# A change to a kernel

A Trainium2 kernel in raw Bass. Each change is traced through the code before it is run; then its result is given, and at the end why.

## The inputs

From the reference program:

~~~python
D_MODEL = 2048
BATCH = 1
SEQ = 256
DEPTH = 2
CHUNK = 64
N_MIXERS = 2
N_FOX = (DEPTH + 1) // 2
N_RWKV = DEPTH // 2
FOX_HEADS = 16
FOX_HEAD_DIM = D_MODEL // FOX_HEADS
Q_BLOCK = 128
RWKV_HEAD_DIM = 64
RWKV_HEADS = D_MODEL // RWKV_HEAD_DIM
DECAY_LORA = 96
AAA_LORA = 96
GATE_LORA = 256
D_FF = 5632
CONV_WIDTH = 3
NORM_EPS = 1e-6
GN_EPS = 64e-5
kernel_name = "hybrid_fox_rwkv7_convffn_adaln"
_drawn_inputs = setup_inputs
def setup_inputs(seed: int = 0) -> dict:
    key = jax.random.key(seed)
    ks = jax.random.split(key, 32)
    D, F, H, N = D_MODEL, D_FF, FOX_HEADS, RWKV_HEAD_DIM
    nrm = lambda k, shape, s: jax.random.normal(k, shape, jnp.float32) * s
    return {
        "x": nrm(ks[0], (BATCH, SEQ, D), 1.0),
        "c": nrm(ks[1], (BATCH, D), 1.0),
        "mod_w": nrm(ks[2], (DEPTH, D, 6 * D), 0.5 * D ** -0.5),
        "mod_b": nrm(ks[3], (DEPTH, 6 * D), 0.01),
        "norm_g": 1.0 + nrm(ks[4], (DEPTH, 4, D), 0.05),
        "fox_w_in": nrm(ks[5], (N_FOX, D, 3 * D + H), D ** -0.5),
        "fox_b_f": jax.random.uniform(ks[6], (N_FOX, H), jnp.float32, 1.0, 5.0),
        "fox_w_out": nrm(ks[7], (N_FOX, D, D), D ** -0.5),
        "rwkv_mu": jax.random.uniform(ks[8], (N_RWKV, 6, D), jnp.float32),
        "rwkv_w0": jax.random.uniform(ks[9], (N_RWKV, D), jnp.float32, -6.0, -1.0),
        "rwkv_w1": nrm(ks[10], (N_RWKV, D, DECAY_LORA), D ** -0.5),
        "rwkv_w2": nrm(ks[11], (N_RWKV, DECAY_LORA, D), 0.1 * DECAY_LORA ** -0.5),
        "rwkv_a0": nrm(ks[12], (N_RWKV, D), 0.1),
        "rwkv_a1": nrm(ks[13], (N_RWKV, D, AAA_LORA), D ** -0.5),
        "rwkv_a2": nrm(ks[14], (N_RWKV, AAA_LORA, D), 0.1 * AAA_LORA ** -0.5),
        "rwkv_g1": nrm(ks[15], (N_RWKV, D, GATE_LORA), D ** -0.5),
        "rwkv_g2": nrm(ks[16], (N_RWKV, GATE_LORA, D), GATE_LORA ** -0.5),
        "rwkv_k_k": 0.85 + nrm(ks[17], (N_RWKV, D), 0.05),
        "rwkv_k_a": 1.0 + nrm(ks[18], (N_RWKV, D), 0.05),
        "rwkv_r_k": nrm(ks[19], (N_RWKV, RWKV_HEADS, N), 0.1),
        "rwkv_w_r": nrm(ks[20], (N_RWKV, D, D), D ** -0.5),
        "rwkv_w_k": nrm(ks[21], (N_RWKV, D, D), D ** -0.5),
        "rwkv_w_v": nrm(ks[22], (N_RWKV, D, D), D ** -0.5),
        "rwkv_w_o": nrm(ks[23], (N_RWKV, D, D), D ** -0.5),
        "rwkv_gn_w": 1.0 + nrm(ks[24], (N_RWKV, D), 0.05),
        "rwkv_gn_b": nrm(ks[25], (N_RWKV, D), 0.01),
        "ffn_w_in": nrm(ks[26], (DEPTH, D, 2 * F), D ** -0.5),
        "ffn_conv_w": nrm(ks[27], (DEPTH, CONV_WIDTH, 2 * F), CONV_WIDTH ** -0.5),
        "ffn_conv_b": nrm(ks[28], (DEPTH, 2 * F), 0.01),
        "ffn_w_out": nrm(ks[29], (DEPTH, F, D), F ** -0.5),
    }
def setup_inputs(seed=0):
    import zlib
    import numpy as np
    out = dict(_drawn_inputs(seed))
    spreads = {}
    factors = {'rwkv_w1': 8.0,
     'rwkv_w2': 8.0,
     'rwkv_a0': 4.289,
     'rwkv_a1': 4.235,
     'rwkv_a2': 4.248,
     'rwkv_gn_w': 4.083,
     'rwkv_gn_b': 8.0,
     'ffn_conv_b': 8.0}
    for name, (base, spread) in spreads.items():
        noise = np.random.default_rng([zlib.crc32(name.encode()), seed]).standard_normal(out[name].shape)
        drawn = base * np.exp(spread * noise) if base else spread * noise
        out[name] = __import__('jax').numpy.asarray(drawn.astype(out[name].dtype))
    for name, factor in factors.items():
        out[name] = (out[name] * factor).astype(out[name].dtype)
    return out
~~~

## The kernel

This version passes the check below. Parts that the changes do not touch are left out, as marked.

~~~python
import math
from contextlib import ExitStack
import numpy as np
import concourse.bass as bass
from concourse import mybir
F32 = mybir.dt.float32
F32R = mybir.dt.float32r
I32 = mybir.dt.int32
ALU = mybir.AluOpType
ACT = mybir.ActivationFunctionType
AX_X = mybir.AxisListType.X
ds = bass.ds
P = 128
D = 2048
S = 256
FF = 5632
KT = D // P
FT = FF // P
TT = S // P
SLAB = 256
NSLAB = D // SLAB
HEADS = 16
GATE_ROWS = 48
# ... lines 24 to 30 stand in the diff
DECAY_RATE = -math.exp(-0.5)
UP_ITERS = FF // SLAB
# ... lines 33 to 39 left out
C_CONVW = 544
C_CONVB = C_CONVW + 6 * 2 * FT
C_ALL = C_CONVB + 2 * 2 * FT
MODT = 96
# ... lines 44 to 50 left out
LEVELS = 6
# ... lines 52 to 69 left out
        lower = (h // m == q // m + 1) & ((q // m) % 2 == 0)
        upper = (q // m == h // m + 1) & ((h // m) % 2 == 0)
# ... lines 72 to 78 left out
    def __init__(self, iters, pattern, early=0, gemv=0):
# ... lines 80 to 82 left out
        self.iters, self.pattern = iters, pattern
# ... lines 84 to 101 left out
    def raw(self, k):
        ring, n = self.place[k]
        return ring * NR + (self.ring0[ring] + n) % NR
# ... lines 105 to 123 left out
    def __init__(self, sem, names, first=""):
        self.sem, self.names, self.first, self.next = sem, names.split(), first.split(), 0
        assert len(set(self.names + self.first)) == len(self.names + self.first), names
    def inc(self, name):
        n = self.next - len(self.first)
        due = self.first[self.next] if n < 0 else self.names[n % len(self.names)]
        assert due == name, (due, name)
        self.next += 1
        return self.sem, 1
    def at(self, name, i=0):
        if name in self.first:
            return self.sem, self.first.index(name) + 1
        return self.sem, i * len(self.names) + (len(self.first) + self.names.index(name) + 1)
# ... lines 137 to 148 left out
def trunk(nc, a, out):
# ... lines 150 to 160 left out
    ph_rkv = [None] + [Phase(4, "W" * 8, early=3) for _ in range(2)]
    ph_chunk = Phase(8, "m" * (KT // 2), gemv=1)
    ph_rwkv_out = Phase(2, "WWWW" + spread(12, KT, "M"), early=4)
    ph_up[1] = Phase(UP_ITERS, "W" * 8, early=4)
    ph_down[1] = Phase(2, "WWWW" + spread(4 * DOWN_PIECES - 4, KT), early=4)
# ... lines 166 to 173 stand in the diff
            return ctx.enter_context(nc.semaphore(name))
        top = nc.sbuf_usable_end
        base = (nc.sbuf_base + 31) // 32 * 32
        O_X = base
        O_XS = O_X + 4 * KT * S
        O_RAW = O_XS + 8 * KT * S
        O_HI = O_RAW + NR * 4096
        O_LO = O_HI + NH * 4096
        O_ACT = O_LO + NH * 4096
        O_SMALL = O_ACT + 8 * FT * S
        def at(name, offset, shape, dt=F32):
            n = 4
            for s in shape[1:]:
                n *= s
            return nc.alloc_sbuf_tensor_at(name, shape, dt, offset=offset), offset + n
        def take(region, name, shape, dt=F32):
            region[0] = (region[0] + 31) // 32 * 32
            t, region[0] = at(name, region[0], shape, dt)
            assert region[0] <= region[1], (name, region)
            return t
        x, _ = at("x", O_X, [P, KT, S])
        xs, _ = at("xs", O_XS, [P, KT, 2, S], F32R)
        y, _ = at("y", O_XS, [P, KT, S])
        sq, _ = at("sq", O_XS + 4 * KT * S, [P, KT, S])
        raw, _ = at("raw", O_RAW, [P, NR, 1024])
        whi, _ = at("whi", O_HI, [P, NH, 4, SLAB], F32R)
        wlo, _ = at("wlo", O_LO, [P, NH, 4, SLAB], F32R)
        act, _ = at("act", O_ACT, [P, FT, 2, S], F32R)
        small = [O_SMALL, top]
        col = take(small, "col", [P, C_ALL])
        con = take(small, "con", [P, K_MAIN])
        mod = take(small, "mod", [P, 2 * MODT])
        cact = take(small, "cact", [P, KT])
        cexp = take(small, "cexp", [P, KT])
        ncol = take(small, "ncol", [P, KT])
# ... lines 209 to 215 stand in the diff
        sqsum, _ = at("sqsum", o_sum_up, [P, 2 * S])
        o_macc = small[0] = (small[0] + 31) // 32 * 32
        o_mfin_up = small[0] = (small[0] + 31) // 32 * 32
        mfin_up = take(small, "mfin_up", [P, 768])
        o_macc = small[0]
        macc = take(small, "macc", [P, 1024])
        mfin = take(small, "mfin", [P, 1024])
        fend = small[0]
        ub, e = at("ub", o_macc, [P, 4, S + 2])
        tb4, _ = at("tb4", o_macc, [P, 4, S])
        vb, e = at("vb", (e + 31) // 32 * 32, [P, 4, S])
        small[0] = max(small[0], e)
# ... lines 228 to 231 left out
        tb8 = take(r, "tb8", [P, 8, S])
# ... lines 233 to 258 left out
        raw2, _ = at("raw2", O_SMALL - NR * 4096, [P, NR, 1024])
        slots = [raw[:, n, :] for n in range(NR)] + [raw2[:, n, :] for n in range(NR)]
        rk, _ = at("rk", O_ACT, [P, KT, 2, S])
        O_V = O_ACT + 8 * KT * S
        O_HB = O_V + 8 * KT * S
        vfm, _ = at("vfm", O_V, [P, KT, S])
# ... lines 265 to 273 left out
        xsb, _ = at("xsb", O_V, [P, KT, 2, S], F32R)
# ... lines 275 to 286 left out
        zsb = take(r1, "zsb", [P, 2, CH, HD])
        lnm = take(r1, "lnm", [P, 2, CH, HD])
# ... lines 289 to 292 left out
        rr, lka, ut, gate, bonv = [], [], [], [], []
# ... lines 294 to 309 left out
        hw0 = take(r, "hw0", [P, 2, KT])
# ... lines 311 to 313 left out
        cst = take(r1, "cst", [P, KT, 32])
        nr8 = take(r1, "nr8", [P, 8])
        sd8 = take(r1, "sd8", [P, 8])
        nrb, _ = at("nrb", o_mfin_up, [P, 8, HD])
        sdb = take(r3, "sdb", [P, 8, HD])
        lw = take(r3, "lw", [P, 4, SLAB])
        rhs_s, _ = at("rhs_s", o_mfin_up + 4 * 8 * HD, [P, 2, HD])
# ... lines 321 to 323 left out
        xout = take(r, "xout", [P, TT, D])
        duo = [ctx.enter_context(nc.psum_tensor(f"ps{b}{b + 1}", [P, 2, 512], F32)) for b in (0, 2)]
# ... lines 326 to 331 stand in the diff
        eps = [con[:, K_EPS:K_EPS + 1], con[:, K_EPS + 1:K_EPS + 2]]
        raw_in = [sem(f"raw_in{n}") for n in range(2 * NR)]
# ... lines 334 to 339 left out
        gemv_out = sem("gemv_out")
# ... lines 341 to 343 left out
        def steps(name, names, first=""):
            return Steps(sem(name), names, first)
        groups = range(4)
# ... lines 347 to 361 stand in the diff
        fg_v = steps("fg_v", "one sel lo z abs min ls neg nhi nlo nparts")
        fx_a = steps("fx_a", "q k v")
        at_pe = steps("at_pe", "s t o")
        at_v = steps("at_v", "sel0 sel1 sm0 sm1 m00 m01 m10 m11 rd d00 d01 d10 d11 p0 p1 lo0 lo1")
        at_a = steps("at_a", "e00 e01 e10 e11 hi0 hi1")
        up = [dict(a1=steps(f"up{n}_a1", "t0 t1 g"), a2=steps(f"up{n}_a2", "t0 t1 hi"),
# ... lines 368 to 376 left out
        hd_pe = steps("hd_pe", "lora lg n2 nx bon")
# ... lines 378 to 383 left out
        pr_v = steps("pr_v", "ub0 arb0 lk0 ub1 arb1 lk1 ln tb "
# ... lines 385 to 394 left out
        mod_w = [feat(a["mod_w"][n]) for n in range(2)]
# ... lines 396 to 425 left out
        def scaled_tile(t):
            return (vb if t // 4 % 2 else tb4)[:, t % 4, :]
# ... lines 428 to 463 left out
        def _(sp):
# ... lines 465 to 540 left out
            def lora_second(i):
                sp.dma_start(lw[0:LORA, 0, :], a["rwkv_w2"][0][:, ds(i * SLAB, SLAB)]).then_inc(lw_in, 16)
                sp.dma_start(lw[0:LORA, 1, :], a["rwkv_a2"][0][:, ds(i * SLAB, SLAB)]).then_inc(lw_in, 16)
                sp.dma_start(lw[:, 2:4, :], a["rwkv_g2"][0].rearrange("(k p) n -> p k n", p=P)[
                    :, :, ds(i * SLAB, SLAB)]).then_inc(lw_in, 16)
            for j in (1, 2):
# ... lines 547 to 549 left out
                if j == 1:
                    sp.wait_ge(*mix_sum.at("sum", 8 * 6 - 1))
                    lora_second(0)
            sp.wait_ge(*norm[2]["a"].at("hi7"))
            sp.dma_start(lvl[:, :, :], a["consts"][:, K_LEVEL:K_LEVEL + LEVELS * P].rearrange(
                "p (l s) -> p l s", l=LEVELS)).then_inc(lvl_in, 16)
            def gemv_pieces(i):
                for k in range(KT // 2):
# ... lines 558 to 578 stand in the diff
            up_pieces(1)
            out_pieces(ph_down[1], w_down[1], DOWN_PIECES, 1, 80)
            for n in range(8):
                sp.wait_ge(*fin_a.at(f"x{n}"))
                cols = slice((n // 2) * 4 * P, (n // 2 + 1) * 4 * P)
                sp.dma_start(out[0].rearrange("(t p) d -> p t d", p=P)[:, n % 2, cols],
                             xout[:, n % 2, cols]).then_inc(out_done, 16)
            sp.wait_ge(out_done, 16 * 8)
        @block.gpsimd
        def _(pool):
            def sum_squares(n):
                o = outp[n]
                for s in range(NSLAB - 1):
                    pool.wait_ge(*o["a"].at("sq", s))
                    src = sq[:, 2 * s:2 * s + 2, :].rearrange("p t s -> p (t s)")
                    if s == 0:
                        pool.tensor_copy(sqsum[:, :], src).then_inc(*o["g"].inc("add"))
# ... lines 596 to 600 left out
            def products(i, q):
                t0, g_ = i * 2, hd_g
# ... lines 603 to 654 left out
        def _(sc):
            def hi(ph, i, w):
                k = ph.w_at[w]
                slot, half = ph.raw(k), ph.half(w)
# ... lines 659 to 661 left out
                sc.activation(whi[:, half, :, :].rearrange("p k n -> p (k n)"), slots[slot],
                              ACT.Copy).then_inc(w_hi, 1)
# ... lines 664 to 670 left out
            def laps(n, body):
                body(0, True)
                with sc.Fori(1, n) as i:
                    body(i, False)
            def x_squares(n, x_ready):
                s = norm[n]
                for g in groups:
                    sc.wait_ge(*x_ready(g))
# ... lines 679 to 685 stand in the diff
                    sc.wait_ge(*s["v"].at(f"t{r_}"))
                    for t in range(2 * r_, 2 * r_ + 2):
                        dst = hb[:, t, 1:S + 1] if n == 2 else xs[:, t, 0, :]
                        last = sc.activation(dst, tb8[:, t % 8, :] if n == 0 else scaled_tile(t), ACT.Identity, bias=shift_col(n, t))
                    last.then_inc(*s["a"].inc(f"hi{r_}"))
            def out_proj(n, ph, per_slab, following=None):
                o = outp[n]
                def low_half(slab):
                    sc.wait_ge(w_used, ph.weight(slab // 4, (slab % 4 + 1) * per_slab - 1))
                    sc.activation(y[:, 2 * slab:2 * slab + 2, :], duo[slab % 2][:, :, S:2 * S],
                                  ACT.Copy).then_inc(*o["a"].inc("b"))
                def squared(slab):
                    sc.wait_ge(*o["u"].at("u", slab))
                    sc.activation(sq[:, 2 * slab:2 * slab + 2, :], y[:, 2 * slab:2 * slab + 2, :],
                                  ACT.Square).then_inc(*o["a"].inc("sq"))
                    if n < 3:
                        if slab == 0:
                            sc.wait_ge(*o["v"].at("gain"))
                        sc.wait_ge(*o["a"].at("sq", slab))
# ... lines 705 to 708 left out
                for slab in range(NSLAB):
                    for q in range(per_slab):
# ... lines 711 to 713 left out
                        done = slab - 1 if behind else slab - 2
                        if q == behind and done >= 0:
                            squared(done)
                if not behind:
                    squared(NSLAB - 2)
                sc.activation(rtab[:, :], eps[0], ACT.Sqrt)
                early(following, 0, 1)
# ... lines 721 to 727 stand in the diff
            sc.activation(cexp[:, :], ps[6][:, 0:KT], ACT.Exp, scale=-1.0).then_inc(*se_a.inc("cexp"))
            sc.dma_start(xtok[:, :, :], a["x"][0].rearrange("(t p) d -> p t d", p=P)).then_inc(x_in, 16)
# ... lines 730 to 941 left out
            def sigmoids(i):
                t0 = i * 2
                sc.wait_ge(*hd_pe.at("lora", i))
                for b, nm in ((1, "sa"), (0, "sw")):
                    for p in range(2):
                        sc.activation(sig[:, b, p, :], ps[4 + b][:, p * S:p * S + S], ACT.Tanh,
                                      bias=hw0[:, b, ds(t0 + p, 1)], scale=0.5).then_inc(*hd_a.inc(f"{nm}{p}"))
            def key_norm(i):
                sc.wait_ge(*hd_pe.at("n2", i))
                sc.activation(nr8[:, :], ps[5][:, 0:8], ACT.Sqrt).then_inc(*hd_a.inc("nrm"))
            def decay_products(i):
                sc.wait_ge(*hd_v.at("cs", i))
                sc.activation(pairs(pcum)[:, :, 1:HD + 1], csum[:, :].rearrange("p (c s) -> p c s", s=HD), ACT.Exp,
                              scale=DECAY_RATE).then_inc(*hd_a.inc("pc"))
                sc.activation(flat(pinv), csum[:, :], ACT.Exp, scale=-DECAY_RATE).then_inc(*hd_a.inc("pinv"))
            def gates(i, q, again):
                sc.wait_ge(*hd_pe.at("lg", i))
                if again:
# ... lines 960 to 966 stand in the diff
                gates(i, q, False)
            def chunk_lap(i, q, prep=True, turn=True, ahead=True):
                n_ = i - 1
                def out(name, bank):
                    if turn:
                        sc.wait_ge(*sc_pe.at(name, n_))
                        sc.activation((rhs_s if name[0] == "r" else sa)[:, :, :].rearrange("p a s -> p (a s)"),
                                      bank[:, 0:2 * HD], ACT.Copy).then_inc(*sc_a.inc(name))
                def tokens_out(name, dst, b):
                    if prep:
                        sc.wait_ge(*pr_pe.at(f"{name}tok", i))
                        sc.activation(dst[q][:, :, :, :].rearrange("p a c s -> p (a c s)"), ps[b][:, :],
                                      ACT.Copy).then_inc(*pr_a.inc(f"{name}t"))
                def z_out(n):
                    if prep:
                        for p in range(2):
                            sc.wait_ge(*pr_pe.at(f"z{n}p{p}", i))
                            sc.activation(zsb[:, p, :, :].rearrange("p c s -> p (c s)"), ps[p][:, 0:S],
                                          ACT.Copy).then_inc(*pr_a.inc(f"z{n}p{p}"))
# ... lines 986 to 993 stand in the diff
                out("sa0", ps[5])
# ... lines 995 to 1002 left out
                if turn:
# ... lines 1004 to 1006 left out
                    sc.activation(flat(yc), ps[6][:, :], ACT.Copy).then_inc(*sc_a.inc("y"))
# ... lines 1008 to 1046 left out
        def _(v):
# ... lines 1048 to 1054 left out
            def adaln(ph, i, m):
# ... lines 1056 to 1068 left out
                v.wait_ge(raw_done, ph.done(i, ph.m_at[m - 1]))
                if kt == KT - 1 and not at_start(i, ph.unit0 + u):
                    v.wait_ge(mod_summed, ph.unit(i, u - 1))
                v.scalar_tensor_tensor(full[:, 0:cols] if kt == KT - 1 else part[:, 0:cols], slots[slot][:, 0:cols],
                                       cact[:, kt:kt + 1], part[:, 0:cols], ALU.mult, ALU.add).then_inc(raw_done, 1)
            def adaln_out(ph, i, u=0):
                n = unit_cols[ph] // P
                v.wait_ge(mod_summed, ph.unit(i, u))
                if ph is ph_first:
                    def both(at_col):
                        return at_col.rearrange("p (b t) -> p b t", b=2)
                    v.tensor_tensor(both(mod[:, 0:2 * KT])[:, :, 4 * u:4 * u + 4], both(pmod[:, 0:n]),
                                    both(col[:, C_MODB:C_MODB + 2 * KT])[:, :, 4 * u:4 * u + 4],
# ... lines 1082 to 1089 stand in the diff
                for c in ph.pattern:
                    if c == "W":
# ... lines 1092 to 1104 left out
                        lo(ph, 0, w)
            def laps(n, body):
# ... lines 1107 to 1117 stand in the diff
                scale = MODT * layer + 3 * KT * which + KT
                v.wait_ge(mod_written, (None, ph_fox_out.unit(1), ph_down[0].unit(1), ph_rwkv_out.unit(1))[n])
                v.scalar_tensor_tensor(gain_in[:, :], mod[:, scale:scale + KT], 1.0,
                                       col[:, C_NORM + 64 * layer + 32 * which:C_NORM + 64 * layer + 32 * which + KT],
                                       ALU.add, ALU.mult).then_inc(*s["v"].inc("gain"))
                v.wait_ge(*s["v"].at("gain"))
                for r_ in range(9):
                    if r_ < 8:
# ... lines 1126 to 1132 stand in the diff
                        v.wait_ge(*s["a"].at(f"hi{r_ - 1}"))
                        for t in range(2 * r_ - 2, 2 * r_):
                            last = v.scalar_tensor_tensor(xs[:, t, 1, :], scaled_tile(t), shift_col(n, t),
# ... lines 1136 to 1142 left out
            def gains(n):
# ... lines 1144 to 1146 left out
                v.wait_ge(mod_written, (ph_fox.unit(6), ph_up[0].unit(0), ph_chunk.unit(7), ph_down[1].unit(1))[n])
                v.tensor_tensor(gain_out[:, :], mod[:, gt:gt + KT], col[:, g0:g0 + KT], ALU.mult).then_inc(
                    *outp[n]["v"].inc("gain"))
            def residual(n, ph, following):
                o = outp[n]
# ... lines 1152 to 1170 stand in the diff
                        v.wait_ge(*o["v"].at(f"t{h}"))
                        v.tensor_tensor(x[:, 4 * h:4 * h + 4, :], x[:, 4 * h:4 * h + 4, :], y[:, 4 * h:4 * h + 4, :],
                                        ALU.add).then_inc(*o["v"].inc(f"x{h}"))
                v.wait_ge(*o["v"].at("x3"))
# ... lines 1175 to 1178 left out
            v.reciprocal(cexp[:, :], cexp[:, :]).then_inc(*se_v.inc("ce"))
# ... lines 1180 to 1196 left out
            def first_scaled(u):
# ... lines 1198 to 1200 left out
                v.scalar_tensor_tensor(gain_in[:, part], mod[:, KT + 4 * u:KT + 4 * u + 4], 1.0,
                                       col[:, C_NORM + 4 * u:C_NORM + 4 * u + 4],
                                       ALU.add, ALU.mult).then_inc(*s["v"].inc(f"gain{u}"))
                v.wait_ge(*s["v"].at(f"gain{u}"))
                for r_ in (2 * u, 2 * u + 1):
# ... lines 1206 to 1212 stand in the diff
                s = norm[0]
                for r_ in (2 * u, 2 * u + 1):
                    v.wait_ge(*s["a"].at(f"hi{r_}"))
                    for t in range(2 * r_, 2 * r_ + 2):
                        last = v.scalar_tensor_tensor(xs[:, t, 1, :], tb8[:, t % 8, :], shift_col(0, t),
                                                      xs[:, t, 0, :].bitcast(F32), ALU.add, ALU.subtract)
                    last.then_inc(*s["v"].inc(f"lo{r_}"))
            def gate_weights():
                v.tensor_copy(oner[:, :], ones[0:GATE_ROWS, :]).then_inc(*fg_v.inc("one"))
# ... lines 1222 to 1473 left out
            v.tensor_copy(cst[:, :, 0], cact[:, :]).then_inc(*pr_v.inc("cst"))
# ... lines 1475 to 1668 left out
        def _(pe):
# ... lines 1670 to 1691 left out
            def paired_tile(ph, q, k, n, w, bank, src):
                kt, half = PIECE_KT * q + k, ph.half(w)
                for m in range(2):
                    pe.matmul(ps[bank + m][:, :], whi[:, half, k, m * P:m * P + P],
                              src[:, kt, :, :].rearrange("p u s -> p (u s)"), start=kt == 0, stop=False,
                              skip_group_check=True)
# ... lines 1698 to 1700 left out
            def paired_slab(ph, i, w0_, bank, src, ready=None, n=4, only=None, between=None):
                for q in range(n) if only is None else only:
                    w = w0_ + q
                    pe.wait_ge(raw_done, ph.done(i, ph.w_at[w]))
                    for k in range(PIECE_KT):
                        if ready and k % 2 == 0 and ready(2 * q + k // 2):
                            pe.wait_ge(*ready(2 * q + k // 2))
# ... lines 1708 to 1711 left out
            def first_rwkv_out(first, count):
                for kt in range(first, first + count):
                    q, k = divmod(kt, PIECE_KT)
                    if k == 0:
                        pe.wait_ge(raw_done, ph_rwkv_out.done(0, ph_rwkv_out.w_at[q]))
                    if kt == KT - 2:
                        pe.wait_ge(*sc_v.ended(8))
                    last = paired_tile(ph_rwkv_out, q, k, 4, q, 0, act)
# ... lines 1720 to 1726 stand in the diff
                    else:
                        pe.wait_ge(raw_done, ph.done(i, ph.m_at[u * KT + KT - 1]))
                    if not at_start(i, ph.unit0 + u):
                        pe.wait_ge(mod_written, ph.unit(i, u - 1))
                full = sums(ph)[1]
                for t in range(n * part // parts, n * (part + 1) // parts):
                    last = pe.matmul(pmod[:, t:t + 1], full[:, t * P:t * P + P], ones[:, 0:1], start=True, stop=True,
# ... lines 1734 to 1746 stand in the diff
                    for s in range(4):
                        if started and i == 0 and s == 0:
                            continue
                        paired_slab(ph, i, s * per_slab, 2 * (s % 2), act, n=per_slab,
                                    ready=(lambda r_: ready if r_ == 2 * per_slab - 2 else None)
                                    if i == 0 and s == 0 else None,
                                    between=(lambda q: adaln_sum(ph, 0, 0, q, 4) if q < 4 else None)
# ... lines 1754 to 1765 stand in the diff
            pe.wait_ge(x_in, 16)
            pe.wait_ge(*se_v.at("cact"))
            for g in range(8):
                if g >= 3:
                    pe.wait_ge(*se_v.at(f"x{g - 3}"))
                for m in range(2):
                    for t in range(TT):
                        last = pe.transpose(ps[4 + g % 3][:, m * S + t * P:m * S + t * P + P],
# ... lines 1774 to 1782 stand in the diff
                pe.wait_ge(*fx_a.at("k", a_))
                pe.wait_ge(*fg_v.at("one"))
                pe.wait_ge(*at_v.at("sel1", a_))
                for h in range(2):
                    for t in range(2):
                        dst = ps[3 + h][:, 0:P] if t == 0 else ps[3 + h][:, P:3 * P]
                        n = P * (t + 1)
                        pe.matmul(dst, qf[:, h, t * P:t * P + P], kf[:, h, 0:n], start=True, stop=False,
                                  skip_group_check=True)
                        last = pe.matmul(dst, oner[:, :], nsel[:, h, 0:n], start=False, stop=True,
                                         skip_group_check=True)
# ... lines 1794 to 1800 left out
            def values(a_):
                pe.wait_ge(*at_v.at("p1", a_))
                pe.wait_ge(*fx_a.at("v", a_))
                for h in range(2):
                    pe.matmul(ps[3 + h][:, 0:S], vt_fox[:, 0, h * P:h * P + P], pt[:, h, 0:S], start=True, stop=False,
                              skip_group_check=True)
# ... lines 1807 to 1809 left out
            def gate_logits(u):
                pe.wait_ge(*fg_v.at("lo"))
                for kt in range(4 * u, 4 * u + 4):
                    for h, (s_, w_) in enumerate(((0, wfh), (1, wfh), (0, wfl))):
                        last = pe.matmul(ps[3][0:GATE_ROWS, 0:S], w_[:, kt, :], xs[:, kt, s_, :],
                                         start=kt == 0 and h == 0, stop=kt == KT - 1 and h == 2)
                if u == 3:
# ... lines 1817 to 1822 stand in the diff
                    slab(ph_first, 0, part, 4, part, xs, tokens=part == 2, only=(u,), step=3)
            def fox_lap(i, first):
                scores(i - 1)
                slab(ph_fox, i - 1, 0, 4, 0, xs,
                     between=None if first else lambda q: adaln_sum(ph_fox, i - 2, 0, q, 3) if q < 3 else None)
# ... lines 1828 to 1876 left out
            def small_mm(dst, lhs, rhs, start=True, stop=True):
                return pe.matmul(dst, lhs, rhs, start=start, stop=stop, skip_group_check=True)
# ... lines 1879 to 1909 left out
            def gemv(i, b):
                if b == 0 and not at_start(i, ph_chunk.unit0):
                    pe.wait_ge(mod_written, ph_chunk.unit(i, -1))
                for k in (2 * b, 2 * b + 1):
                    pe.wait_ge(raw_in[ph_chunk.raw(k)], ph_chunk.landed(i, k))
                waited(pe)
                for k in (2 * b, 2 * b + 1):
# ... lines 1917 to 1925 stand in the diff
                pe.wait_ge(*hd_a.at("sa1", i))
                pe.wait_ge(*hd_g.at("sqk", i))
                compact(ps[5], 0, sqk, hd_pe.inc("n2"))
            def kk_spread(i):
                pe.wait_ge(*hd_v.at("nrc", i))
                waited(pe)
                spread_out(ps[5], nrb, hd_pe.inc("nx"))
            def bonuses(i):
# ... lines 1934 to 1950 stand in the diff
                def turned(name, bank, src, *ready, by=i64):
                    for r_ in ready:
                        pe.wait_ge(*r_)
                    waited(pe)
                    for p in range(2):
                        for c in range(CH):
                            for h in heads:
                                last_ = small_mm(bank[h, (p * CH + c) * HD:(p * CH + c + 1) * HD],
                                                 src[h, p, c * HD:(c + 1) * HD], by[h, :])
                    last_.then_inc(*c_.inc(name))
                def by_kk_r(name, bank, src, p, *ready):
# ... lines 1962 to 1964 left out
                    for c in range(CH):
                        for h in heads:
                            last_ = small_mm(bank[h, c * P:c * P + P], src[h, p, c * HD:(c + 1) * HD],
# ... lines 1968 to 1992 left out
                def state_y(c):
# ... lines 1994 to 1997 left out
                    if c < CH - 1:
                        for p in range(2):
                            for h in heads:
                                dst = ps[4][h, P + p * HD:P + p * HD + HD]
                                small_mm(dst, btok[w][h, p, c, :], sa[h, p, :], True, False)
                                last_ = small_mm(dst, ktok[w][h, p, c, :], vtok[w][h, p, c, :], False, True)
                        last_.then_inc(*sc_pe.inc(f"m{c}"))
                    for p in range(2):
                        for h in heads:
# ... lines 2007 to 2010 left out
                            last_ = small_mm(dst, sa[h, p, :], arb[w][h, p, c, :], False, True)
                    last_.then_inc(*sc_pe.inc(f"y{c}"))
                def z_mm(n):
                    if not prep:
                        return
                    for p in range(2):
                        pe.wait_ge(*(pr_v.at("tb", i) if n == 1 else pr_v.at(f"u{n - 1}p{p}", i)))
# ... lines 2018 to 2028 stand in the diff
                def u_mm(n):
                    if not prep:
                        return
                    for p in range(2):
                        pe.wait_ge(*pr_a.at(f"z{n}p{p}", i))
# ... lines 2034 to 2045 stand in the diff
                if prep:
# ... lines 2047 to 2052 left out
                pe.wait_ge(*pr_v.ended(i))
# ... lines 2054 to 2176 left out
~~~

## The check

Each version is built for the chip and then run in the instruction-level simulator with its race detector on. The run must end, and the outputs must be finite and agree with the reference within bounds. A version can fail by a data race, a semaphore race, a deadlock, NaN or inf, wrong values, a read of memory that it has not written, or a refusal by the build. The simulator fills memory that was never written with NaN and refuses most reads of bytes that still belong to an earlier tile. The race detector takes semaphore waits and drains, with what follows from them, as order. Queue order serves between TensorE's matmuls and transposes, except in the row-tile case below; on another engine it does not order a compute instruction's write after an earlier compute instruction's read, whatever the distance. It also counts as data races, when nothing orders them, two engines on one PSUM bank and 32-partition quadrant, reads included; two matmuls from different row tiles of one tiling mode into one bank and quadrant; and two Pool instructions in which different Q7 cores both read or both write the same 16 partitions, the cores being counted from each operand's start partition. A wait on an engine's compute instruction covers its earlier compute instructions. Most reads of SBUF or PSUM bytes last written under another tensor's name are refused, padding included.

## Change 1, to the kernel above

~~~diff
--- before.py
+++ after.py
@@ -24,7 +24,6 @@
 LORA = 96
 HD = 64
 CH = S // HD
-HB = HD // 2
 NR, NH = 4, 4
 PIECE_KT = 4
 NORM_EPS, GN_EPS = 1e-6, 64e-5
@@ -166,8 +165,6 @@
     unit_cols = {ph_first: 1024, ph_fox: 768, ph_fox_out: 1024, ph_up[0]: 768, ph_down[0]: 1024, ph_chunk: 384, ph_rwkv_out: 1024, ph_down[1]: 1024}
     unit_tile0 = {ph_fox: 32, ph_fox_out: 74, ph_up[0]: 90, ph_down[0]: MODT + 30, ph_chunk: MODT + 40, ph_rwkv_out: MODT + 64,
                   ph_down[1]: MODT + 80}
-    def chunk_tiles(i):
-        return (46 + 2 * i, 2) if not isinstance(i, int) or i < 6 else (58 + 3 * (i - 6), 3)
     ctx = ExitStack()
     with ctx:
         def sem(name):
@@ -209,7 +206,8 @@
         pcol = take(small, "pcol", [P, 4, 2])
         gain_in = take(small, "gain_in", [P, KT])
         gain_out = take(small, "gain_out", [P, KT])
-        rs = take(small, "rs", [P, S])
+        rt = take(small, "rt", [P, TT])
+        rdiag = take(small, "rdiag", [P, TT, P])
         rtab = take(small, "rtab", [P, 1])
         o_sum_up = small[0] = (small[0] + 31) // 32 * 32
         macc_up = take(small, "macc_up", [P, 768])
@@ -326,6 +324,7 @@
         ps = [duo[b // 2][:, b % 2, :] for b in range(4)]
         ps += [ctx.enter_context(nc.psum_tensor(f"ps{b}", [P, 512], F32)) for b in range(4, 8)]
         pmod = ps[7]
+        rs = ps[5][:, 0:S]
         ident, ones, blk = (con[:, k:k + P] for k in (K_ID, K_ONE, K_BLK))
         i64 = con[:, K_I64:K_I64 + HD]
         centred = con[:, K_CEN:K_CEN + HD]
@@ -347,15 +346,15 @@
         se_pe = steps("se_pe", "c x0 x1 x2 x3 x4 x5 x6 x7 rows")
         se_v = steps("se_v", "csum ce cact x0 x1 x2 x3 x4 x5 x6 x7 cols ncol")
         se_a = steps("se_a", "cexp")
-        norm = [dict(v=steps(f"norm{n}_v", ("rinv " if n == 0 else "rinv gain ") + (
+        norm = [dict(v=steps(f"norm{n}_v", ("rinv rd0 rd1 " if n == 0 else "rinv rd0 rd1 gain ") + (
                          " ".join(f"t{r}" for r in range(8)) if n == 2 else
                          " ".join(f"gain{u} t{2 * u} t{2 * u + 1} lo{2 * u} lo{2 * u + 1}" for u in groups) if n == 0 else
                          "t0 " + " ".join(f"t{r + 1} lo{r}" for r in range(7)) + " lo7")),
                      a=steps(f"norm{n}_a", "sq0 sq1 sq2 sq3 root " + " ".join(f"hi{r}" for r in range(8))),
-                     pe=steps(f"norm{n}_pe", "sum")) for n in range(4)]
+                     pe=steps(f"norm{n}_pe", "sum roots")) for n in range(4)]
         outp = [dict(a=steps(f"out{n}_a", "b sq" if n == 3 else "b sq y"), u=steps(f"out{n}_u", "u"), g=steps(f"out{n}_g", "add"),
-                     pe=steps(f"out{n}_pe", "sum"), root=steps(f"out{n}_root", "root"),
-                     v=steps(f"out{n}_v", "gain rinv t0 t1 x0 t2 x1 t3 x2 x3"))
+                     pe=steps(f"out{n}_pe", "sum roots"), root=steps(f"out{n}_root", "root"),
+                     v=steps(f"out{n}_v", "gain rinv rd0 rd1 t0 t1 x0 t2 x1 t3 x2 x3"))
                 for n in range(4)]
         fg_pe = steps("fg_pe", "z")
         fg_a = steps("fg_a", "hi e l")
@@ -558,21 +557,17 @@
                     slot = ph_chunk.raw(k)
                     if not at_start(i, k - NR + 1):
                         sp.wait_ge(gemv_used, i * (KT // 4) + ((k - NR) // 2 + 1))
-                    tile, n = chunk_tiles(i)
-                    sp.dma_start(slots[slot][:, 0:2 * n * P].rearrange("p (k n) -> p k n", k=2),
-                                 mod_w[1][:, 2 * k:2 * k + 2, ds(tile * P, n * P)]).then_inc(raw_in[slot], 16)
+                    sp.dma_start(slots[slot][:, 0:768].rearrange("p (k n) -> p k n", k=2),
+                                 mod_w[1][:, 2 * k:2 * k + 2, ds(i * 384 + 40 * P, 384)]).then_inc(raw_in[slot], 16)
             sp.wait_ge(w_used, ph_rkv[2].weight(3, 7))
             for i in range(2):
                 sp.wait_ge(*hd_pe.at("lg", i))
                 lora_second(i + 1)
                 gemv_pieces(i)
-            with sp.Fori(2, ph_chunk.iters - 2) as i:
+            with sp.Fori(2, ph_chunk.iters - 1) as i:
                 sp.wait_ge(*hd_pe.at("lg", i))
                 lora_second(i + 1)
                 gemv_pieces(i)
-            sp.wait_ge(*hd_pe.at("lg", ph_chunk.iters - 2))
-            lora_second(ph_chunk.iters - 1)
-            gemv_pieces(ph_chunk.iters - 2)
             gemv_pieces(ph_chunk.iters - 1)
             sp.wait_ge(gemv_used, ph_chunk.iters * KT // 4)
             out_pieces(ph_rwkv_out, w_o, 4, 1, 64)
@@ -679,7 +674,7 @@
                     sc.activation(sq[:, 4 * g:4 * g + 4, :], x[:, 4 * g:4 * g + 4, :], ACT.Square).then_inc(
                         *s["a"].inc(f"sq{g}"))
                 sc.wait_ge(*s["pe"].at("sum"))
-                sc.activation(rs[:, :], ps[3][:, 0:S], ACT.Sqrt, bias=eps[0], scale=1.0 / D).then_inc(*s["a"].inc("root"))
+                sc.activation(rt[:, :], ps[3][:, 0:TT], ACT.Sqrt, bias=eps[0], scale=1.0 / D).then_inc(*s["a"].inc("root"))
             def x_hi(n, which=range(8)):
                 s = norm[n]
                 for r_ in which:
@@ -721,7 +716,7 @@
                 low_half(NSLAB - 1)
                 squared(NSLAB - 1)
                 sc.wait_ge(*o["pe"].at("sum"))
-                sc.activation(rs[:, :], ps[4][:, 0:S], ACT.Sqrt, bias=eps[0], scale=1.0 / D).then_inc(
+                sc.activation(rt[:, :], ps[4][:, 0:TT], ACT.Sqrt, bias=eps[0], scale=1.0 / D).then_inc(
                     *o["root"].inc("root"))
                 early(following, 2, 3)
             sc.wait_ge(*se_pe.at("c"))
@@ -960,7 +955,7 @@
                     sc.wait_ge(*sc_v.at("o", i - 2))
                 sc.activation(flat(gate[q]), ps[6][:, :], ACT.Copy).then_inc(*hd_a.inc("gate"))
             def chunk_head(i, q):
-                sc.wait_ge(*pr_v.at("hw0"))
+                sc.wait_ge(*pr_v.at("pone"))
                 sigmoids(i)
                 key_norm(i)
                 decay_products(i)
@@ -986,8 +981,7 @@
                 def gemv_result():
                     if prep:
                         sc.wait_ge(gemv_used, i * (KT // 4) + KT // 4)
-                        n = chunk_tiles(i)[1] * P
-                        sc.activation(mfin[:, 0:n], ps[7][:, 0:n], ACT.Copy).then_inc(gemv_out, 1)
+                        sc.activation(mfin[:, 0:384], ps[7][:, 0:384], ACT.Copy).then_inc(gemv_out, 1)
                 tokens_out("v", vtok, 1)
                 out("rhs0", ps[4])
                 tokens_out("b", btok, 2)
@@ -1082,8 +1076,6 @@
                                     ALU.add).then_inc(mod_written, 1)
                     return
                 t = i * (n * ph.units) + (unit_tile0[ph] + u * n)
-                if ph is ph_chunk:
-                    t, n = MODT + chunk_tiles(i)[0], chunk_tiles(i)[1]
                 v.tensor_tensor(mod[:, ds(t, n)], pmod[:, 0:n], col[:, ds(t + C_MODB, n)], ALU.add).then_inc(mod_written, 1)
             def pieces(ph, i, hooks=None, w0=0, n=None):
                 w, m, last = -w0, 0, n or ph.nw
@@ -1107,11 +1099,17 @@
                 body(0, True)
                 with v.Fori(1, n) as i:
                     body(i, False)
+            def inverse_roots(steps_, spread_done):
+                v.reciprocal(rt[:, :], rt[:, :]).then_inc(*steps_.inc("rinv"))
+                v.wait_ge(*steps_.at("rinv"))
+                for t in range(TT):
+                    v.tensor_scalar(rdiag[:, t, :], ident, rt[:, t:t + 1], None, ALU.mult).then_inc(
+                        *steps_.inc(f"rd{t}"))
+                v.wait_ge(*spread_done)
             def x_root(n):
                 s = norm[n]
                 v.wait_ge(*s["a"].at("root"))
-                v.reciprocal(rs[:, :], rs[:, :]).then_inc(*s["v"].inc("rinv"))
-                v.wait_ge(*s["v"].at("rinv"))
+                inverse_roots(s["v"], s["pe"].at("roots"))
             def x_norm(n):
                 s = norm[n]
                 layer, which = divmod(n, 2)
@@ -1126,7 +1124,7 @@
                         if r_ >= 4:
                             v.wait_ge(*(s["a"].at(f"hi{r_ - 4}") if n == 2 else s["v"].at(f"lo{r_ - 4}")))
                         for t in range(2 * r_, 2 * r_ + 2):
-                            last = v.scalar_tensor_tensor(scaled_tile(t), x[:, t, :], gain_in[:, t:t + 1], rs[:, :],
+                            last = v.scalar_tensor_tensor(scaled_tile(t), x[:, t, :], gain_in[:, t:t + 1], rs,
                                                           ALU.mult, ALU.mult)
                         last.then_inc(*s["v"].inc(f"t{r_}"))
                     if r_ >= 1 and n != 2:
@@ -1152,19 +1150,18 @@
                 if n < 3:
                     v.wait_ge(*o["a"].at("y", NSLAB - 1))
                 v.wait_ge(*o["root"].at("root"))
-                v.reciprocal(rs[:, :], rs[:, :]).then_inc(*o["v"].inc("rinv"))
-                v.wait_ge(*o["v"].at("rinv"))
+                inverse_roots(o["v"], o["pe"].at("roots"))
                 if n < 3:
                     adaln_out(ph, 1, 0)
                 for g in range(5):
                     if g < 4 and n == 3:
                         for t in range(4 * g, 4 * g + 4):
-                            last = v.scalar_tensor_tensor(y[:, t, :], y[:, t, :], gain_out[:, t:t + 1], rs[:, :],
+                            last = v.scalar_tensor_tensor(y[:, t, :], y[:, t, :], gain_out[:, t:t + 1], rs,
                                                           ALU.mult, ALU.mult)
                         last.then_inc(*o["v"].inc(f"t{g}"))
                     elif g < 4:
                         v.tensor_tensor(y[:, 4 * g:4 * g + 4, :], y[:, 4 * g:4 * g + 4, :],
-                                        rs[:, :].unsqueeze(1).broadcast_to([P, 4, S]), ALU.mult).then_inc(
+                                        rs.unsqueeze(1).broadcast_to([P, 4, S]), ALU.mult).then_inc(
                                             *o["v"].inc(f"t{g}"))
                     if g:
                         h = g - 1
@@ -1206,7 +1203,7 @@
                     if r_ >= 4:
                         v.wait_ge(*s["v"].at(f"lo{r_ - 4}"))
                     for t in range(2 * r_, 2 * r_ + 2):
-                        last = v.scalar_tensor_tensor(tb8[:, t % 8, :], x[:, t, :], gain_in[:, t:t + 1], rs[:, :],
+                        last = v.scalar_tensor_tensor(tb8[:, t % 8, :], x[:, t, :], gain_in[:, t:t + 1], rs,
                                                       ALU.mult, ALU.mult)
                     last.then_inc(*s["v"].inc(f"t{r_}"))
             def first_lo(u):
@@ -1720,7 +1717,7 @@
                     if k == PIECE_KT - 1:
                         last.then_inc(w_used, 1)
             def adaln_sum(ph, i, u=0, part=0, parts=1):
-                n = chunk_tiles(i)[1] if ph is ph_chunk else unit_cols[ph] // P
+                n = unit_cols[ph] // P
                 if part == 0:
                     if ph is ph_chunk:
                         pe.wait_ge(gemv_out, i + 1)
@@ -1734,13 +1731,26 @@
                                      skip_group_check=True)
                 if part == parts - 1:
                     last.then_inc(mod_summed, 1)
+            def token_sums(bank, tile, first, end):
+                for t in range(TT):
+                    last = pe.matmul(bank[:, t:t + 1], tile[:, t * P:t * P + P], ones[:, 0:1], start=first and t == 0,
+                                     stop=end, skip_group_check=True)
+                return last
+            def inverse_roots(ready, done):
+                for t in range(TT):
+                    pe.wait_ge(*ready.at(f"rd{t}"))
+                    last = pe.matmul(ps[5][:, t * P:t * P + P], ones, rdiag[:, t, :], start=True, stop=True,
+                                     skip_group_check=True)
+                last.then_inc(*done.inc("roots"))
             def x_sum(n):
                 s = norm[n]
                 for t in range(KT):
                     if t % 4 == 0:
                         pe.wait_ge(*s["a"].at(f"sq{t // 4}"))
-                    last = pe.matmul(ps[3][:, 0:S], ones, sq[:, t, :], start=t == 0, stop=t == KT - 1)
+                    last = token_sums(ps[3], sq[:, t, :], t == 0, t == KT - 1)
                 last.then_inc(*s["pe"].inc("sum"))
+                if n:
+                    inverse_roots(s["v"], s["pe"])
             def out_proj(n, ph, per_slab, ready, started=False):
                 o = outp[n]
                 for i in range(2):
@@ -1754,12 +1764,17 @@
                                     if i == 1 and s == 0 else None)
                 pe.wait_ge(*o["g"].at("add", NSLAB - 2))
                 for m in range(2):
-                    pe.matmul(ps[4][:, 0:S], ones, sqsum[:, m * S:m * S + S], start=m == 0, stop=False)
+                    token_sums(ps[4], sqsum[:, m * S:m * S + S], m == 0, False)
                 pe.wait_ge(*o["a"].at("sq", NSLAB - 1))
                 for m in range(2):
-                    last = pe.matmul(ps[4][:, 0:S], ones, sq[:, KT - 2 + m, :], start=False, stop=m == 1)
+                    last = token_sums(ps[4], sq[:, KT - 2 + m, :], False, m == 1)
                 last.then_inc(*o["pe"].inc("sum"))
-                adaln_sum(ph, 1, 0)
+                adaln_sum(ph, 1, 0, 0, 2)
+                if n == 3:
+                    adaln_sum(ph, 1, 0, 1, 2)
+                inverse_roots(o["v"], o["pe"])
+                if n < 3:
+                    adaln_sum(ph, 1, 0, 1, 2)
             pe.wait_ge(const_in, 16)
             pe.wait_ge(c_in, 16)
             pe.transpose(ps[6][:, 0:KT], ctok[:, :], ident[0:KT, 0:KT]).then_inc(*se_pe.inc("c"))
@@ -1774,9 +1789,10 @@
                                             xtok[:, t, (2 * g + m) * P:(2 * g + m) * P + P], ident)
                 last.then_inc(*se_pe.inc(f"x{g}"))
             x_sum(0)
-            pe.wait_ge(*norm[0]["a"].at("root"))
             pe.wait_ge(rows_in, 16 * (NROWS))
             for b, n in enumerate(ROW_COUNTS):
+                if b == 12:
+                    pe.wait_ge(*norm[0]["a"].at("root"))
                 last = pe.transpose(ps[b // 4][:, (b % 4) * P:(b % 4) * P + n], crow[0:n, b, :], ident[0:n, 0:n])
             last.then_inc(*se_pe.inc("rows"))
             def scores(a_):
@@ -1817,6 +1833,8 @@
                     last.then_inc(*fg_pe.inc("z"))
             for u in groups:
                 adaln_sum(ph_first, 0, u)
+                if u == 0:
+                    inverse_roots(norm[0]["v"], norm[0]["pe"])
                 pe.wait_ge(*norm[0]["v"].at(f"lo{2 * u + 1}"))
                 gate_logits(u)
                 for part in range(3):
@@ -1917,9 +1935,8 @@
                     for e in range(2):
                         kt = 2 * k + e
                         g = kt % 4
-                        n = chunk_tiles(i)[1] * P
-                        last = pe.matmul(ps[7][32 * g:32 * g + 32, 0:n], cst[:, kt, :],
-                                         slots[ph_chunk.raw(k)][:, n * e:n * e + n], start=b == 0, stop=b == 3,
+                        last = pe.matmul(ps[7][32 * g:32 * g + 32, 0:384], cst[:, kt, :],
+                                         slots[ph_chunk.raw(k)][:, 384 * e:384 * e + 384], start=b == 0, stop=b == 3,
                                          skip_group_check=True, tile_position=(0, 32 * g))
                 last.then_inc(gemv_used, 1)
             def kk_norms(i):
@@ -1934,17 +1951,12 @@
                 pe.wait_ge(*hd_g.at("rk1", i))
                 pe.wait_ge(*hd_v.at("kkn", i))
                 wide(ps[5], dec, hd_pe.inc("bon"))
-            def keep_busy(n):
-                for _ in range(n):
-                    pe.matmul(ps[7][:, 0:P], ident, ones, start=True, stop=True, skip_group_check=True)
             def chunk_head(i, q):
+                pe.wait_ge(*pr_v.at("pone"))
                 loras(i)
                 lora_gate(i, False)
                 kk_norms(i)
-                pe.wait_ge(*pr_v.at("pone"))
-                keep_busy(12)
                 kk_spread(i)
-                keep_busy(3)
                 bonuses(i)
             def chunk_lap(i, q, prep=True, turn=True, ahead=True):
                 c_, n_, w = pr_pe, i - 1, 1 - q
@@ -2018,11 +2030,6 @@
                         waited(pe)
                         for c in range(CH):
                             for h in heads:
-                                if n == LEVELS - 1:
-                                    lower = slice(h.start + HB, h.stop)
-                                    last_ = small_mm(ps[p][h.start:h.start + HB, c * HD + HB:(c + 1) * HD],
-                                                     lnm[lower, p, c, 0:HB], ut[q][lower, p, c, 0, HB:HD])
-                                    continue
                                 last_ = small_mm(ps[p][h, c * HD:(c + 1) * HD], lnm[h, p, c, :],
                                                  ut[q][h, p, c, 0, :])
                         last_.then_inc(*c_.inc(f"z{n}p{p}"))
@@ -2034,12 +2041,8 @@
                         waited(pe)
                         for c in range(CH):
                             for h in heads:
-                                if n == LEVELS - 1:
-                                    upper = slice(h.start, h.start + HB)
-                                    last_ = small_mm(ps[2 + p][upper, c * P + HB:c * P + HD], ut[q][upper, p, c, 1, 0:HB],
-                                                     zsb[upper, p, c, HB:HD])
-                                else:
-                                    small_mm(ps[2 + p][h, c * P:c * P + HD], ut[q][h, p, c, 1, :], zsb[h, p, c, :])
+                                last_ = small_mm(ps[2 + p][h, c * P:c * P + HD], ut[q][h, p, c, 1, :], zsb[h, p, c, :])
+                                if n < LEVELS - 1:
                                     last_ = small_mm(ps[2 + p][h, c * P + HD:(c + 1) * P], zsb[h, p, c, :],
                                                      ut[q][h, p, c, 1, :])
                         last_.then_inc(*c_.inc(f"u{n}p{p}"))
~~~

### Trace

1. Hunks in order.
- `HB` and `chunk_tiles` go.
- SBUF `rs` becomes `rt` [P,2] plus `rdiag` [P,2,128]; the name `rs` now means `ps[5][:, 0:S]`.
- Step lists gain `rd0 rd1` (Vector) and `roots` (PE).
- SP gemv pieces become a uniform 384 columns from tile 40.
- ACT roots write `rt` from two PSUM columns; `chunk_head` waits `pone`, not `hw0`; `mfin` copy is 384 wide.
- Vector gets `inverse_roots`, and `rs` reads move to PSUM.
- PE gets `token_sums` and `inverse_roots`, a split `adaln_sum`, a later `root` wait in the rows loop, no `keep_busy`, `pone` first, and full 64x64 products at the last level.

2. Names used after removal. `HB` appeared in `z_mm` and `u_mm`, both rewritten; `chunk_tiles` appeared in SP, ACT, Vector, `adaln_sum` and `gemv`, all rewritten. No printed user remains.

3. Space. `rs` took 1024 bytes per partition; `rdiag` takes 2*128*4 = 1024 and `rt` 8, padded to 32. Growth is about 32 bytes; the total cannot be formed from the printed lines.

4. Does the new sum compute the same statistic? `pe.matmul(bank[:, t:t + 1], tile[:, t * P:...], ones[:, 0:1], start=first and t == 0, ...)` has a stationary operand of 128 features by 128 tokens, so partition m of column t holds the sum for token 128t+m. At kt=0, t=0 the start clears the bank's written-bits. At t=1 there is no start and the bit of column 1 is clear, so it overwrites. From kt=1 to 15 both columns add. The Trainium skill's PSUM page states exactly this one-start idiom for disjoint columns. `out_proj` starts at m=0, t=0 and then adds three more tiles. Both correct.

5. Does the spread return the right layout? `rdiag[:, t, :] = ident * rt[:, t]` is diagonal; `ones.T @ rdiag` puts `rt[n, t]` in column n of every partition. `start=True` at t=1 clears bits only; columns 0:128 keep their data, and Vector reads data. `rs` is therefore all 256 values on all partitions, as before.

6. Legality. `scalar_tensor_tensor(..., x, gain_in, rs)` has one PSUM tensor input, and `tensor_tensor(y, rs.broadcast)` has one too; the page's limit is one. The `tensor_scalar` scalar is an SBUF [P,1] in fp32. `ident` was loaded before PE's `const_in` wait, and Vector's `root` wait follows PE's sum, so it is ordered.

7. Step counters. For n>=1, `x_root` does rinv, rd0, rd1, then `x_norm` does gain: this matches `"rinv rd0 rd1 gain "`. For n=0, gain0 follows rd1. `outp` is gain, rinv, rd0, rd1, t0: `gains` runs first, then `residual`. PE increments `sum`, then `roots`. The asserts hold.

8. Vector's own pipeline: rinv is waited before rd0; PE waits each `rd{t}`; Vector waits `roots` before reading `rs`. `rt` is next rewritten by ACT after a PE `sum` that depends on squares of x updated after these reads. `rdiag` is rewritten only after `roots`, which closes PE's read.

9. Bank 5 before the spread: who may still be reading it? The entry transposes use `ps[4 + g % 3]`, so g=7 lands in bank 5, read under `se_v` x7 by Vector, earlier than rd0. ACT readers (`out("sa0", ps[5])`, `key_norm`) precede ACT's `root` in its program, and Vector waited `root`. A wait on a compute instruction covers that engine's earlier compute instructions, so PE's wait on `rd0`, which Vector issues after its wait on `root`, covers both.

10. Bank 5 while `rs` is being read: what can PE write? In `out_proj`, slabs use banks 2*(s%2)+m, that is 0 to 3, sums bank 4, pmod bank 7. For n<3, after `roots` PE runs `adaln_sum` (bank 7), then `x_sum` (bank 3), whose spread into bank 5 waits the next norm's `rd0`, made after the residual. In the first phase PE continues with `gate_logits` in bank 3 and `slab(ph_first, 0, part, 4, part, ...)` for part 0 to 2 while Vector still scales groups u=1 to 3; the helper's body is left out, but 2*256 columns fit one bank each. Scores write banks 3 and 4 later, after lo7. After norms 1 and 3 the first up slab cannot finish before lo7, hence after the last `rs` read; its own bank is in left-out lines, as are those for the work after norm 2.

11. Deadlock in the residual? PE runs sum, `adaln_sum(ph,1,0,0,2)`, spread, then part 1 for n<3. Part 0 waits `raw_done` and `mod_written` of the prior unit; both are Vector work ahead of `residual`, whose printed body has no earlier hidden `adaln_out`. Vector waits `roots` before `adaln_out`, and part 1 comes after the spread: no cycle. For n=3, `gains(3)` needs `mod_written` of unit 1 of `ph_down[1]`, and so `mod_summed`, before rinv; there both parts precede the spread. This distinction closes the cycle that a uniform order would have made.

12. Norm 0: PE issues the spread after `adaln_sum(ph_first, 0, 0)`, which needs Vector's first unit of products. Would Vector sit in `x_root(0)` first? Its call is in lines left out; a call ahead of that unit would be a cycle. `x_sum` omits the spread only for n=0, but that alone decides nothing. This remains open.

13. Rows loop: for b<12 the transposes fill banks 0 to 2, which no printed line uses before. At b=12 bank 3 is entered, after `root`, ACT's read of columns 0:2. The bank is guarded exactly where it is first touched.

14. Gemv. The source column is 384i + 40*128 and the destination tile 96+40+3i: i=0 gives 136..138, i=3 gives 145..147, i=7 gives 157..159. Gate use ends at tile 159, so coverage meets `ph_rwkv_out` at MODT+64. Does that collide with `ph_down[0]`, MODT+30 plus 16 tiles, ending at MODT+45? Tiles 40..45 are computed twice from the same inputs. They belong to the layer-1 gate, read by `gains(2)` after chunk unit 7. Redundant, not wrong. Slot use is 768 of 1024 floats; the SP loop covers 0, 1, 2..6, 7, with `lora_second` reaching 7.

15. Matmul `slots[...][:, 384*e:...]` matches the packing `(k n)`; bank 7 columns 0:384 and `mfin` 0:384 agree, and n=3 in `adaln_sum`. Widths of 384 were already used at i=6,7.

16. Removed `keep_busy` wrote only scratch in bank 7; `gemv` opens with its own start per column strip. `pone` moves ahead of `loras`, and ACT waits it instead of `hw0`. This needs `pone` to follow `hw0` in Vector's setup and not to depend on the head; those lines are left out.

17. Last level. Full `z` contracts 64 rows of `lnm`. With the level mask for m=32, `lower` selects rows 32..63 and columns 0..31 only. Whole 64-row tiles go to the same banks as at n<5. The Vector write of `lnm` is left out; likely both forms give the same result.

18. Weighing. No printed line fails. The riskiest new access is Vector's PSUM read of `rs` against PE's rewriting of bank 5; `v.wait_ge(*spread_done)` and PE's `ready.at(f"rd{t}")` close it. What remains is a possible deadlock at norm 0 or an ordering gap over `pone`, both on unseen lines. The forecast is a pass.

Verdict before the run: it passes the check (chance of passing: 80 in 100).

### Result

The version passed the check. It also gave the right result on a Trainium2 chip.

## Why change 1 passed

A near version deadlocked:

~~~text
DeadlockException: Deadlock detected!
simulate(): machine quiescent with 50 timeline(s) still parked — deadlock:
  core 0 I-10587: parked on SemWait { wait: SyncWait { sync_type: semaphore, id: 111, ant_name: Some("mod_summed"), wait_mode: sem_ge_imm, wait_value: Some(33), wait_reg: None }, receive_overhead_ns: 7 }
  core 0 I-2326: parked on SemWait { wait: SyncWait { sync_type: semaphore, id: 210, ant_name: Some("fin_a"), wait_mode: sem_ge_imm, wait_value: Some(1), wait_reg: None }, receive_overhead_ns: 0 }
[cut]
~~~

From that version to this one:

~~~diff
--- before.py
+++ after.py
@@ -1771,6 +1771,9 @@
                 last.then_inc(*o["pe"].inc("sum"))
                 adaln_sum(ph, 1, 0, 0, 2)
+                if n == 3:
+                    adaln_sum(ph, 1, 0, 1, 2)
                 inverse_roots(o["v"], o["pe"])
-                adaln_sum(ph, 1, 0, 1, 2)
+                if n < 3:
+                    adaln_sum(ph, 1, 0, 1, 2)
             pe.wait_ge(const_in, 16)
             pe.wait_ge(c_in, 16)
~~~

The riskiest place is the order of bank 7's column sums and the root spread on TensorE. Rule, from the code: a part of `adaln_sum` that Vector needs before `rinv` must be issued before `inverse_roots`, because that helper waits for Vector's `rd0`.

For n < 3 Vector passes `v.wait_ge(*spread_done)` first and only then runs `adaln_out(ph, 1, 0)`, so part 1 may follow the spread. For n = 3 that call is skipped, while `gains` waits for `ph_down[1].unit(1)`. Hence `if n == 3: adaln_sum(ph, 1, 0, 1, 2)` stands before the spread.

The near version issued part 1 after the spread for every n. Its message shows a wait for `mod_summed` at 33. The printed tile starts, unit widths and loop counts give 4+7+2+6+2+8+2+2 = 33 units, so 33 is the last unit, `ph_down[1].unit(1)`. The parked instruction is likely Vector's `adaln_out`; its call for n = 3 is left out. TensorE then waits for `rd0`, which Vector cannot reach. The `fin_a` wait at 1 follows: the SP stores wait for results that never come.

`rs` in bank 5 is safe: `ready.at(f"rd{t}")` orders TensorE's write and `spread_done` Vector's read.

The trace in hindsight. Step 11 decided it: "both parts precede the spread" for n = 3, which the near run's deadlock confirms. Steps 8 and 14 state a reason wrongly. Step 8 names only squares of x, while the rewrite of `rt` in `out_proj` follows sums of squares of y; the order holds there too. Step 14's "Gate use ends at tile 159" should say that the chunk phase's writes end there, since a gate has only 16 tiles. The pass settles the doubts left open in step 12 (where `x_root(0)` is called) and step 16 (`pone` after `hw0`): neither hangs. Step 10 (some banks), step 12, step 16 and step 17 (the masked write of `lnm`) rested on left-out lines. The chip run also gave the right result. Step 18's possible norm 0 deadlock is not in the passing version.

To carry over. When a TensorE step that waits for another engine is placed ahead of existing work, check for each call variant whether that engine needs that work before it can signal; here n = 3 needed the opposite order from n < 3.
